# A change to a kernel

A Trainium2 kernel in Tile. Each change is traced through the code before it is run; then its result is given, and at the end why.

## The inputs

From the reference program:

~~~python
D_MODEL = 1024
BATCH = 1
SEQ = 512
DEPTH = 2
GRID_W = 64
CTX_LEN = 256
N_BRANCH = 4
BRANCH_W = 512
RW_HEADS = 8
RW_HEAD = 64
RW_C = RW_HEADS * RW_HEAD
RW_DECAY_LORA = 64
RW_ICLR_LORA = 64
RW_GN_EPS = 64e-5
RW_SHIFT_W = 3 * RW_C + RW_DECAY_LORA + RW_ICLR_LORA
CONV_CH = 512
CONV_K = 31
CONV_LN_EPS = 1e-5
WA_HEADS = 8
WA_KV_HEADS = 2
WA_HEAD = 64
WA_GROUP = WA_HEADS // WA_KV_HEADS
WINDOW = 128
BLOCK = 128
WA_SCALE = WA_HEAD ** -0.5
MLA_HEADS = 8
MLA_Q_RANK = 256
MLA_KV_RANK = 128
MLA_NOPE = 64
MLA_ROPE = 32
MLA_V = 64
MLA_SCALE = (MLA_NOPE + MLA_ROPE) ** -0.5
ROPE_BASE = 10000.0
NORM_EPS = 1e-6
IN_SPLITS = (
    ("rw", RW_SHIFT_W),
    ("cv_glu", 2 * CONV_CH),
    ("wa_q", WA_HEADS * WA_HEAD),
    ("wa_k", WA_KV_HEADS * WA_HEAD),
    ("wa_v", WA_KV_HEADS * WA_HEAD),
    ("mla_dq", MLA_Q_RANK),
    ("mla_dkv", MLA_KV_RANK),
    ("mla_kr", MLA_ROPE),
    ("z", N_BRANCH * BRANCH_W),
    ("gate", N_BRANCH * D_MODEL),
)
~~~

The reference program's inputs, by name, type and shape:

~~~text
x: float32 [1, 512, 1024]
c: float32 [1, 1024]
ctx: float32 [1, 256, 1024]
c_ctx: float32 [1024]
norm_w: float32 [2, 1024]
ada_w: float32 [2, 1024, 3072]
ada_b: float32 [2, 3072]
w_in: float32 [2, 1024, 10016]
rwkv_mu: float32 [2, 1664]
rwkv_w0: float32 [2, 2, 512]
rwkv_w_up: float32 [2, 2, 64, 512]
rwkv_a0: float32 [2, 2, 512]
rwkv_a_up: float32 [2, 2, 64, 512]
rwkv_k_k: float32 [2, 512]
rwkv_k_a: float32 [2, 512]
rwkv_r_k: float32 [2, 8, 64]
rwkv_gn_w: float32 [2, 512]
rwkv_gn_b: float32 [2, 512]
conv_w: float32 [2, 31, 512]
conv_b: float32 [2, 512]
conv_ln_w: float32 [2, 512]
conv_ln_b: float32 [2, 512]
attn_sink: float32 [2, 8]
mla_q_norm: float32 [2, 256]
mla_q_up: float32 [2, 256, 768]
mla_kv_norm: float32 [2, 128]
mla_kv_up: float32 [2, 128, 1024]
w_branch: float32 [2, 4, 512, 1024]
w_out: float32 [2, 1024, 1024]
final_norm_w: float32 [1024]
~~~

## The kernel

This version passes the check below. Parts that the changes do not touch are left out, as marked.

~~~python
import math
from contextlib import ExitStack
import numpy as np
import concourse.bass as bass
import concourse.tile as tile
from concourse import mybir
F32 = mybir.dt.float32
F32R = mybir.dt.float32r
BF16 = mybir.dt.bfloat16
AF = mybir.ActivationFunctionType
ALU = mybir.AluOpType
AX = mybir.AxisListType
PSUM = bass.MemoryType.PSUM
DRAM = bass.MemoryType.DRAM
D = 1024
KT = 8
TC, TX = 256, 512
TT_ = TC + TX
NL = 2
SEG_C, SEG_X = (0, TC), (TC, TT_)
C0 = math.exp(-0.5)
NCH = TT_ // 64
NCC = TC // 64
GT, GC, NG = 256, 4, 3
TILES = {}
def _tile_columns():
    cols = []
    def add(name, lst):
        TILES[name] = len(cols)
        cols.append(list(lst) + [-1] * (128 - len(lst)))
# ... lines 31 to 62 left out
def branch_rows(b, i):
    if b == 2:
        return list(range(64 * i, 64 * i + 64)) + list(range(64 * (4 + i), 64 * (4 + i) + 64))
    return list(range(128 * i, 128 * i + 128))
COLS = _tile_columns()
NT = len(COLS)
PAR = {}
def _par_layout():
    off = 0
    for name, n in (("nw", 8), ("adab", 24), ("mu", 13), ("w0", 8), ("a0", 8), ("kk", 4), ("ka", 4),
                    ("rk", 4), ("gnw", 4), ("gnb", 4), ("cb", 4), ("clw", 4), ("clb", 4), ("qn", 2),
                    ("kvn", 1), ("sink", 8), ("cw", 124), ("fnw", 8)):
        PAR[name] = (off, n)
        off += n
    return off
NPAR = _par_layout()
CST = {}
def _constants():
# ... lines 81 to 83 left out
    def add(name, a):
        nonlocal off
        CST[name] = (off, a.shape[1])
        parts.append(a.astype(f))
        off += a.shape[1]
# ... lines 89 to 92 left out
    add("mask", np.tile(np.concatenate([strict, incl], 1), (2, 1)))
    add("blk", np.kron(np.eye(2), np.ones((64, 64))))
    add("ones", np.ones((128, 128)))
    add("eye2", np.tile(np.eye(64), (2, 1)))
    add("scan", np.tile((np.arange(GT) % 64 != 0).astype(f)[None], (128, 1)))
    add("sel", (np.arange(128)[:, None] % 32 == np.arange(2)[None, :]).astype(f))
    return np.concatenate(parts, 1)
CONST = _constants()
NCONST = CONST.shape[1]
def _rope_tables():
# ... lines 103 to 105 left out
    def tab(q4):
        freqs = (np.float32(10000.0) ** (-np.arange(q4, dtype=f) / f(q4))).astype(f)
        cos, sin = np.zeros((4 * q4, TX), f), np.zeros((4 * q4, TX), f)
        for h in range(2):
            ang = pos[h][None, :] * freqs[:, None]
            for m in range(2):
                rows = slice(2 * q4 * h + q4 * m, 2 * q4 * h + q4 * (m + 1))
                cos[rows] = np.cos(ang)
                sin[rows] = np.sin(ang) * (-1 if m == 0 else 1)
        return cos, sin
# ... lines 116 to 125 left out
    return np.concatenate([np.tile(c, (2, 1)), np.tile(s, (2, 1)), m, rot, lo, hi], 1).astype(f)
ROPE = _rope_tables()
def pack(inp):
    f = np.float32
    A = {k: np.asarray(v) for k, v in inp.items()}
# ... lines 131 to 151 left out
    def put(name, a):
        o, n = PAR[name]
        par[:, :, o:o + n] = a.reshape(NL, n, 128).transpose(0, 2, 1)
# ... lines 155 to 169 left out
class Net:
    def __init__(self, es, tc, a, out, taps=None):
        self.es, self.tc, self.nc, self.a, self.out = es, tc, tc.nc, a, out
        self.taps = taps or {}
        self.uid = 0
        nc = self.nc
        self.cp = es.enter_context(tc.tile_pool(name="const", bufs=1))
        self.hp = es.enter_context(tc.tile_pool(name="hx", bufs=KT))
        self.wp = es.enter_context(tc.tile_pool(name="w", bufs=2))
        self.ps = es.enter_context(tc.tile_pool(name="ps", bufs=1, space=PSUM))
        self.dr = es.enter_context(tc.tile_pool(name="dr", bufs=1, space=DRAM))
        self.cst = self.cp.tile([128, NCONST], F32, name="cst")
        nc.sync.dma_start(self.cst, a["cst"])
    def n(self, s):
        self.uid += 1
        return f"{s}_{self.uid}"
    def c(self, name):
        o, n = CST[name]
        return self.cst[:, o:o + n]
    def pm(self, name, i=0, n=1):
        o, _ = PAR[name]
        return self.par[:, o + i:o + i + n]
    def pd(self, n=512):
        return self.ps.tile([128, n], F32, tag="d", name=self.n("d"), bufs=2)
    def pD(self, n):
        return self.psum("D", [128, 512], 4)[:, :n]
    def psum(self, tag, shape, bufs):
        return self.pp.tile(shape, F32, tag=tag, name=self.n(tag), bufs=bufs)
    def pA(self, shape):
        return self.psum("A", shape, 3)
    def pB(self, shape):
        return self.psum("B", shape, 1)
    def pE(self, shape):
        return self.psum("E", shape, 1)
    def pS(self):
        return self.psum("S", [128, 1024], 2)
    def pT(self, shape):
        return self.psum("T", shape, 1)
    def tap(self, name, ap):
        if name in self.taps:
            self.nc.sync.dma_start(self.taps[name], ap)
    def split_w(self, src, n=1024, pool=None, bufs=3, raws=None):
# ... lines 212 to 214 left out
        for o in range(0, n, 512):
            raw = (raws or self.wp).tile([128, 512], F32, tag="raw", name=self.n("raw"), bufs=3)
            hi = pool.tile([128, 512], F32R, tag="wh", name=self.n("wh"), bufs=bufs)
            lo = pool.tile([128, 512], F32R, tag="wl", name=self.n("wl"), bufs=bufs)
# ... lines 219 to 224 left out
    def mm3(self, ps, wh, wl, xh, xl, first, last):
        mm = self.nc.tensor.matmul
        mm(ps, lhsT=wh, rhs=xh, start=first, stop=False)
        mm(ps, lhsT=wh, rhs=xl, start=False, stop=False)
        mm(ps, lhsT=wl, rhs=xh, start=False, stop=last)
    def dense(self, w, xs, segs, psum=None):
        outs = []
        nk = len(xs)
        for s0, s1 in segs:
            ps = (psum or self.pd)(s1 - s0)
            outs.append(ps)
            for h, (wh, wl) in enumerate(w):
                for i in range(4):
                    k, c = 4 * h + i, slice(128 * i, 128 * i + 128)
                    self.mm3(ps, wh[:, c], wl[:, c], xs[k][0][:, s0:s1], xs[k][1][:, s0:s1], k == 0, k == nk - 1)
        return outs
    def proj(self, l, name, segs):
        if (name, segs) in self.begun:
            return self.begun.pop((name, segs))
        return self.dense(self.split_w(self.a["w_in"][l, TILES[name]]), self.hx, segs)
    def begin(self, l, pool):
        names = ("wa", "k0", "v0")
        self.urgent = BP[l]
        ws = [self.split_w(self.a["w_in"][l, TILES[nm]], pool=pool, bufs=6, raws=pool if l else None) for nm in names]
        self.urgent = 0
        for seg in (SEG_C, SEG_X):
            for nm, w in zip(names, ws):
                psum = None if seg == SEG_X and nm != "wa" else self.pD
                self.begun[nm, (seg,)] = self.dense(w, self.hx, (seg,), psum)
    def silu_c(self, xp):
        nc, cp = self.nc, self.cp
        cT = xp.tile([128, 16], F32, name="cT")
        nc.sync.dma_start(cT, self.a["cT"])
        th = xp.tile([128, 16], F32, name="cth")
        nc.scalar.activation(th, cT, AF.Tanh, scale=0.5)
        nc.vector.tensor_scalar(out=th, in0=th, scalar1=0.5, scalar2=0.5, op0=ALU.mult, op1=ALU.add)
        self.sc = cp.tile([128, KT, 32], F32, name="silc")
        nc.vector.memset(self.sc, 0.0)
        nc.vector.tensor_tensor(out=self.sc[:, :, 0:2], in0=cT.rearrange("p (k j) -> p k j", j=2),
                                in1=th.rearrange("p (k j) -> p k j", j=2), op=ALU.mult)
    def ada(self, pool, bufs, psum, l, fts, mod, par):
        nc = self.nc
        m = min(2, len(fts))
        for g in range(0, len(fts), m):
            bank = psum([128, 130 * m])
            ps, pm = bank[:, :128 * m], bank[:, 128 * m:]
            for x, ft in enumerate(fts[g:g + m]):
                for h in range(2):
                    raw = pool.tile([128, 512], F32, tag="araw", name=self.n("ada"), bufs=bufs)
# ... lines 274 to 277 left out
            s = pool.tile([128, 128 * m], F32, tag="adas", name=self.n("adas"), bufs=min(bufs, 2))
# ... lines 279 to 285 left out
    def ada_later(self, n=1):
        for _ in range(min(n, len(self.later))):
            self.ada(self.gp, 1, self.pT, *self.later.pop(0))
    def layer_params(self, l):
        nc, cp = self.nc, self.cp
        par = cp.tile([128, NPAR], F32, tag="par", name=f"par{l}", bufs=2)
        nc.sync.dma_start(par, self.a["par"][l])
        mod = cp.tile([128, 24, 2], F32, tag="mod", name=f"mod{l}", bufs=2)
        return par, mod
    def derived(self):
        nc = self.nc
        d = self.cp.tile([128, 64], F32, tag="dpar", name=self.n("dpar"), bufs=1)
        self.dp = {}
        off = 0
        for name, src, m, b in (("mu1", "mu", -1.0, 1.0), ("muh", "mu", 0.5, 0.0), ("w0h", "w0", 0.5, 0.0),
                                ("a0h", "a0", 0.5, 0.0), ("ka1", "ka", -0.5, 1.0), ("kah", "ka", 0.5, 0.0)):
            n = PAR[src][1]
            nc.vector.tensor_scalar(out=d[:, off:off + n], in0=self.pm(src, 0, n), scalar1=m, scalar2=b,
                                    op0=ALU.mult, op1=ALU.add)
            self.dp[name] = d[:, off:off + n]
            off += n
    def rstd(self, out, ps, scale, eps):
        nc = self.nc
        nc.vector.tensor_scalar(out=out, in0=ps, scalar1=scale, scalar2=eps, op0=ALU.mult, op1=ALU.add)
        nc.scalar.activation(out, out, AF.Sqrt)
        for i in range(0, out.shape[-1], 128):
            nc.vector.reciprocal(out[:, i:i + 128], out[:, i:i + 128])
    def norm_mod(self, pool, j, xt, sums):
        nc = self.nc
        if j == 0:
            self.modA = self.cp.tile([128, KT, 2], F32, tag="modA", name=self.n("modA"), bufs=1)
            self.hx = [(self.hp.tile([128, TT_], F32R, tag="hxh", name=self.n("hxh")),
                        self.hp.tile([128, TT_], F32R, tag="hxl", name=self.n("hxl"))) for k in range(KT)]
        A = self.modA
        s0, s1 = (SEG_C, SEG_X)[j]
        n = s1 - s0
        rs = pool.tile([128, n], F32, tag=f"rs{j}", name=self.n("rs"), bufs=1)
        self.rstd(rs, sums, 1.0 / D, 1e-6)
        for k in range(KT):
            hi, lo = self.hx[k]
            sh = self.mod[:, k, j:j + 1]
            if j == 0:
                nc.vector.scalar_tensor_tensor(out=A[:, k], in0=self.mod[:, 8 + k, :], scalar=1.0,
                                               in1=self.pm("nw", k, 1).to_broadcast([128, 2]),
                                               op0=ALU.add, op1=ALU.mult)
            t = pool.tile([128, n], F32, tag=f"hxt{j}", name=self.n("hxt"), bufs=3)
            nc.vector.scalar_tensor_tensor(out=t, in0=xt[k][:, s0:s1], scalar=A[:, k, j:j + 1],
                                           in1=rs, op0=ALU.mult, op1=ALU.mult)
            nc.scalar.activation(hi[:, s0:s1], t, AF.Identity, bias=sh)
            nc.vector.scalar_tensor_tensor(out=lo[:, s0:s1], in0=t, scalar=sh,
                                           in1=hi[:, s0:s1].bitcast(F32), op0=ALU.add, op1=ALU.subtract)
    def shift_mix(self, rp, ps, m, o):
        nc = self.nc
        n = o.shape[-1]
        f = rp.tile([128, TX + 2], F32, tag="f", name=self.n("f"), bufs=FB)
        nc.gpsimd.memset(f[:, 0:n + 2:n + 1], 0.0)
        nc.scalar.copy(f[:, 1:1 + n], ps)
        nc.gpsimd.tensor_tensor(out=o, in0=f[:, 0:n], in1=f[:, 2:2 + n], op=ALU.add)
        nc.scalar.activation(f[:, 1:1 + n], f[:, 1:1 + n], AF.Identity, scale=self.dp["mu1"][:, m:m + 1])
        nc.vector.scalar_tensor_tensor(out=o, in0=o, scalar=self.dp["muh"][:, m:m + 1],
                                       in1=f[:, 1:1 + n], op0=ALU.mult, op1=ALU.add)
    def rwkv(self, l, rp):
        nc = self.nc
        self.last = l == NL - 1
        both = (SEG_C, SEG_X)
        early = (("f", TX + 2, FB), ("stg", TX, STG), ("cu", TX + 30, 1), ("cacc", TX, 1), ("wa", TT_, 1))
        for tag, n, bufs in (("KB", 1024, 4), ("KR", 1024, 4), ("v2", 512, 4), ("KBt", 512, 2), ("VU", 512, 2),
                             ("X0", 256, 2), ("Xc", 128, 2), ("M", 128, 3), ("MD", 128, 2), ("o0", 256, 1),
                             ("o1", 512, 1), ("gsq", 256, 1)) + (early if l else ()) + (("G", 1024, 7),):
            rp.tile([128, n], F32, tag=tag, name=self.n(tag), bufs=bufs)
        self.TM = rp.tile([128, 2 * NCH, 64], F32, tag="TM", name=self.n("TM"), bufs=1)
        right = ExitStack()
        self.rq = rq = right.enter_context(self.tc.tile_pool(name=f"q{l}", bufs=1, side="right", reuse_waits="tile"))
        for tag, n, bufs in (("wup", 256, 1), ("k", GT, 1), ("v", GT, 1), ("r", GT, 1), ("tmp", GT, 4), ("kk", GT, 1),
                             ("th", GT, 1), ("kd", GT, 2), ("B", 1024, 1)):
            rq.tile([128, n], F32, tag=tag, name=self.n(tag), bufs=bufs)
        wa = rp.tile([128, TT_], F32, tag="wa", name=self.n("wa"), bufs=1)
        self.rkv = {}
        def lora(segs):
            for ps, (s0, s1) in zip(self.proj(l, "wa", segs), segs):
                self.shift_mix(rp, ps, 12, wa[:, s0:s1])
                nc.scalar.activation(wa[0:64, s0:s1], wa[0:64, s0:s1], AF.Tanh)
        units = self.side_units(l, rp)
        def fill(n):
            for _ in range(min(n, len(units))):
                units.pop(0)()
        for segs in ((SEG_C,), (SEG_X,)):
            lora(segs)
            self.rwkv_proj(l, rp, 0, "kv", segs)
        if not self.last:
            self.rwkv_proj(l, rp, 0, "r", both)
        else:
            self.rwkv_proj(l, rp, 0, "r", (SEG_X,))
        self.urgent = 1
        st = self.rwkv_state(l, rp, 0)
        for g in range(NG):
            self.rwkv_prep(rp, g, wa, st)
        self.rwkv_gram(rp, st)
        self.rwkv_factors(st, *self.rwkv_inverse(rp, st))
        self.rwkv_proj(l, rp, 1)
        fill(FILL[0])
        for p in range(4):
            nxt = None
            if p < 3:
                nxt = self.rwkv_state(l, rp, p + 1)
                self.rwkv_prep(rp, 0, wa, nxt)
            for c in (0, 2, 4, 6):
                self.rwkv_chunk(rp, st, c)
            if nxt:
                for g in range(1, NG):
                    self.rwkv_prep(rp, g, wa, nxt)
            self.rwkv_chunk(rp, st, 8)
            if nxt:
                self.rwkv_gram(rp, nxt)
                diag = self.rwkv_inverse(rp, nxt)
            self.rwkv_chunk(rp, st, 10)
            if nxt:
                self.rwkv_factors(nxt, *diag)
            if p == 2:
                right.close()
                self.window_inputs(l)
            self.rwkv_post(rp, p, st)
            if p == 3:
                self.window_rope()
            if p < 2:
                self.rwkv_proj(l, rp, p + 2)
            fill(FILL[p + 1])
            st = nxt
        fill(len(units))
    def rwkv_proj(self, l, rp, p, names="kvr", segs=(SEG_C, SEG_X)):
        nc = self.nc
        for nm in names:
            sg = (SEG_X,) if self.last and nm == "r" else segs
            if (nm, p) not in self.rkv:
                self.rkv[nm, p] = self.dr.tile([128, TT_], F32, tag=f"{nm}mix", name=self.n(f"{nm}mix"), bufs=4)
            for ps, (s0, s1) in zip(self.proj(l, f"{nm}{p}", sg), sg):
                t = self.stage(rp, s1 - s0)
                self.shift_mix(rp, ps, 4 * "rkv".index(nm) + p, t)
                nc.sync.dma_start(self.rkv[nm, p][:, s0:s1], t)
    def stage(self, rp, n):
        return rp.tile([128, TX], F32, tag="stg", name=self.n("stg"), bufs=STG)[:, :n]
    def rwkv_state(self, l, rp, p):
        nc = self.nc
        st = {"p": p, "KB": {}, "KR": {}, "v2": {}, "M": None, "o": {}, "c": None}
        st["wup"] = self.rq.tile([128, 2, 128], F32, tag="wup", name=self.n("wup"), bufs=1)
        nc.sync.dma_start(st["wup"], self.a["w_up"][l].rearrange("p (d c) -> p d c", d=2)[:, :, 128 * p:128 * p + 128])
        st["Dl"] = rp.tile([128, 2, NCH], F32, tag="Dl", name=self.n("Dl"), bufs=2)
        st["bon"] = self.dr.tile([128, TT_], F32, tag="bon", name=self.n("bon"), bufs=2)
        return st
    def rwkv_prep(self, rp, g, wa, st):
        nc = self.nc
        p = st["p"]
        s0, s1 = GT * g, GT * g + GT
        n = GT
        readout = not (self.last and g == 0)
        for x in ((0,) if g == 0 else (1, 2) if g == 1 else ()):
            st["KB"][x] = rp.tile([128, 2, GC, 2, 64], F32, tag="KB", name=self.n("KB"), bufs=4)
            st["KR"][x] = rp.tile([128, GC, 2, 2, 64], F32, tag="KR", name=self.n("KR"), bufs=4)
            st["v2"][x] = rp.tile([128, GC, 2, 64], F32, tag="v2", name=self.n("v2"), bufs=4)
        dest = (g, (0, 2, 1)[g])
        ch = lambda ap: ap.rearrange("p (c t) -> p c t", t=64)
        T = lambda nm, tag="tmp", bufs=4: self.rq.tile([128, GT], F32, tag=tag, name=self.n(nm), bufs=bufs)
        V, S, P = nc.vector, nc.scalar, nc.gpsimd
        col = lambda nm, i: self.pm(nm, i)
        dcol = lambda nm, i: self.dp[nm][:, i:i + 1]
        Dl = st["Dl"]
        k, v, r = T("k", "k", 1), T("v", "v", 1), T("r", "r", 1)
        nc.sync.dma_start(k, self.rkv["k", p][:, s0:s1])
        nc.sync.dma_start(v, self.rkv["v", p][:, s0:s1])
        if readout:
            nc.sync.dma_start(r, self.rkv["r", p][:, s0:s1])
        P.tensor_copy(st["v2"][dest[0]][:, :, 1, :], ch(v))
        S.copy(st["v2"][dest[1]][:, :, 0, :], ch(v)[:, ::-1, ::-1])
        sq = T("sq")
        S.activation(sq, k, AF.Square, scale=col("kk", p))
        ps = self.pE([128, n])
        nc.tensor.matmul(ps, lhsT=self.c("blk"), rhs=sq, start=True, stop=True)
        kk = T("kk", "kk", 1)
        V.tensor_scalar(out=kk, in0=ps, scalar1=1e-24, scalar2=None, op0=ALU.max)
        V.reciprocal(kk, kk)
        V.scalar_tensor_tensor(out=kk, in0=k, scalar=col("kk", p), in1=kk, op0=ALU.mult, op1=ALU.mult)
        kds = []
        for d in range(2):
            rv = (lambda ap: ap) if d == 0 else (lambda ap: ap[:, ::-1])
            KB, KR, c0 = st["KB"][dest[d]], st["KR"][dest[d]], GC * dest[d]
            dc = 4 * d + p
            ps = self.pE([128, n])
            nc.tensor.matmul(ps, lhsT=st["wup"][64:128, d], rhs=wa[64:128, s0:s1],
                             start=True, stop=True)
            th = T("th", "th", 1)
            S.activation(th, ps, AF.Tanh, bias=dcol("a0h", dc), scale=0.5)
            kd = T("kd", "kd", 2)
            S.activation(kd, th, AF.Identity, bias=dcol("ka1", p), scale=dcol("kah", p))
            P.tensor_tensor(out=kd, in0=kd, in1=k, op=ALU.mult)
            kds.append(kd)
            V.scalar_tensor_tensor(out=th, in0=th, scalar=1.0, in1=kk, op0=ALU.add, op1=ALU.mult)
            ps = self.pE([128, n])
            nc.tensor.matmul(ps, lhsT=st["wup"][0:64, d], rhs=wa[0:64, s0:s1],
                             start=True, stop=True)
            lw = T("lw")
            S.activation(rv(lw), ps, AF.Tanh, bias=dcol("w0h", dc), scale=0.5)
            V.tensor_scalar(out=lw, in0=lw, scalar1=-0.5 * C0, scalar2=-0.5 * C0, op0=ALU.mult, op1=ALU.add)
            L = T("L")
            V.tensor_tensor_scan(out=L, data0=self.c("scan"), data1=lw, initial=0.0, op0=ALU.mult, op1=ALU.add)
            E = self.rq.tile([128, GC, 65], F32, tag="E", name=self.n("E"), bufs=1)
            P.memset(E[:, :, 0:1], 1.0)
            S.activation(E[:, :, 1:65], ch(L), AF.Exp)
            S.activation(lw, L, AF.Exp, scale=-1.0)
            en = lw
            V.tensor_copy(Dl[:, d, c0:c0 + GC], E[:, :, 64])
            xk, xb = (1, 0) if d == 0 else (0, 1)
            V.scalar_tensor_tensor(out=KR[:, :, 0, d, :], in0=ch(rv(k)), scalar=col("kk", p), in1=E[:, :, 0:64],
                                   op0=ALU.mult, op1=ALU.mult)
            if readout:
                V.tensor_tensor(out=KR[:, :, 1, d, :], in0=ch(rv(r)), in1=E[:, :, 1:65], op=ALU.mult)
            V.tensor_tensor(out=KB[:, d, :, xk, :], in0=ch(rv(kd)), in1=ch(en), op=ALU.mult)
            V.scalar_tensor_tensor(out=KB[:, d, :, xb, :], in0=ch(rv(th)), scalar=0.5, in1=ch(en),
                                   op0=ALU.mult, op1=ALU.mult)
        if readout:
            P.tensor_tensor(out=kds[0], in0=kds[0], in1=kds[1], op=ALU.add)
            V.scalar_tensor_tensor(out=kds[0], in0=r, scalar=col("rk", p), in1=kds[0], op0=ALU.mult, op1=ALU.mult)
            ps = self.pE([128, n])
            nc.tensor.matmul(ps, lhsT=self.c("blk"), rhs=kds[0], start=True, stop=True)
            bv = T("bv")
            V.tensor_tensor(out=bv, in0=v, in1=ps, op=ALU.mult)
            nc.sync.dma_start(st["bon"][:, s0:s1], bv)
    def rwkv_gram(self, rp, st):
        nc = self.nc
        mask = self.c("mask")
        st["G"] = []
        for c in range(0, NCH, 2):
            x, cl = c // GC, c % GC
            KB, KR = st["KB"][x], st["KR"][x]
            w = 64 if (self.last and x == 0) else 128
            G = rp.tile([128, 2, 2, 2, 128], F32, tag="G", name=self.n("G"), bufs=NCH // 2 + 1)
            st["G"].append(G)
            pss = [self.pA([128, 2, 2, 128]) for j in range(2)]
            for i in range(2):
                for d in range(2):
                    for j in range(2):
                        rows = slice(64 * j, 64 * j + 64)
                        nc.tensor.matmul(pss[j][:, i, d, :w],
                                         lhsT=KB[rows, d, cl + i].rearrange("p a b -> p (a b)"),
                                         rhs=KR[rows, cl + i, 0:w // 64, d, :],
                                         start=True, stop=True)
            for j, ps in enumerate(pss):
                nc.vector.tensor_tensor(out=G[:, j, :, :, :w].rearrange("p i d w -> p (i d) w"),
                                        in0=ps[:, :, :, :w].rearrange("p i d w -> p (i d) w"),
                                        in1=mask[:, :w].unsqueeze(1).to_broadcast([128, 4, w]), op=ALU.mult)
    def rwkv_inverse(self, rp, st):
        nc = self.nc
        V, S, P = nc.vector, nc.scalar, nc.gpsimd
        Gs = st["G"]
        nb = 2 * NCH
        T = lambda nm, tag: self.rq.tile([128, 32, 32], F32, tag=tag, name=self.n(nm), bufs=1)
        AT, B, X = T("AT", "AT"), T("B", "B"), T("X", "X")
        P.memset(AT[:, :, nb:32], 0.0)
        for x, G in enumerate(Gs):
            for d in range(2):
                for h in range(2):
                    b = slice(64 * d + 32 * h, 64 * d + 32 * h + 32)
                    S.copy(AT[b, :, 4 * x:4 * x + 4].rearrange("p t q -> p q t"),
                           G.rearrange("p j i d t -> p (j i) d t")[b, :, d, 32 * h:32 * h + 32])
        flat = lambda t: t.rearrange("p a b -> p (a b)")
        V.transpose(out=flat(B), in_=flat(AT))
        P.memset(X, 0.0)
        P.memset(flat(X)[:, ::33], 1.0)
        tmp = self.rq.tile([128, 256], F32, tag="Xt", name=self.n("Xt"), bufs=1)
        for t in range(31, 0, -1):
            w = 32 - t
            tv = tmp[:, :t * w].rearrange("p (s c) -> p s c", c=w)
            V.tensor_tensor(out=tv, in0=B[:, t, 0:t].unsqueeze(2).to_broadcast([128, t, w]),
                            in1=X[:, t:t + 1, t:32].to_broadcast([128, t, w]), op=ALU.mult)
            V.tensor_tensor(out=X[:, 0:t, t:32], in0=X[:, 0:t, t:32], in1=tv, op=ALU.subtract)
        U, TA = T("U", "AT"), T("TA", "B")
        V.transpose(out=TA.rearrange("p q s -> p s q"), in_=X)
        V.transpose(out=U.rearrange("p q t -> p t q"), in_=X.rearrange("p s t -> p t s"))
        return U, TA
    def rwkv_factors(self, st, U, TA):
        nc = self.nc
        S, P = nc.scalar, nc.gpsimd
        TM, nb = self.TM, 2 * NCH
        Y = self.rq.tile([128, 32, 32], F32, tag="X", name=self.n("Y"), bufs=1)
        Gq = [G.rearrange("p j i d t -> p (j i) d t") for G in st["G"]]
        pss = []
        for q0, q1 in ((0, 16), (16, 24)):
            ps = self.pA([128, q1 - q0, 32])
            for q in range(q0, q1):
                for d in range(2):
                    a, b = slice(64 * d, 64 * d + 32), slice(64 * d + 32, 64 * d + 64)
                    nc.tensor.matmul(ps[b, q - q0, :], lhsT=Gq[q // 4][a, q % 4, d, 32:64], rhs=TA[a, q, :],
                                     start=True, stop=True)
            for d in range(2):
                b = slice(64 * d + 32, 64 * d + 64)
                S.copy(Y[b, q0:q1, :], ps[b])
            ps = self.pA([128, q1 - q0, 32])
            for q in range(q0, q1):
                for d in range(2):
                    a, b = slice(64 * d, 64 * d + 32), slice(64 * d + 32, 64 * d + 64)
                    nc.tensor.matmul(ps[a, q - q0, :], lhsT=Y[b, q, :], rhs=U[b, q, :], start=True, stop=True)
            pss.append((q0, q1, ps))
        for d in range(2):
# ... lines 588 to 596 left out
    def rwkv_chunk(self, rp, st, c):
        cur = st["c"] or self.chunk_front(rp, st, c)
        st["c"] = self.chunk_front(rp, st, c + 2) if c + 2 < NCH else None
        self.chunk_back(rp, st, c, *cur)
    def chunk_front(self, rp, st, c):
# ... lines 602 to 605 left out
        g, cl = c // GC, c % GC
        KB, v2, G = st["KB"][g], st["v2"][g], st["G"][c // 2]
        T = lambda nm, shape, bufs=2: rp.tile(shape, F32, tag=nm, name=self.n(nm), bufs=bufs)
        psa = self.pA([128, 2, 2, 128])
        psb = self.pA([128, 2, 2, 2, 64])
        for i in range(2):
            for d in range(2):
                nc.tensor.transpose(psa[:, i, d], KB[:, d, cl + i].rearrange("p a b -> p (a b)"), ident)
        for i in range(2):
            nc.tensor.transpose(psb[:, 0, i].rearrange("p a b -> p (a b)"),
                                v2[:, cl + i].rearrange("p a b -> p (a b)"), ident)
        KBt = T("KBt", [128, 2, 2, 2, 64])
        VU = T("VU", [128, 2, 2, 2, 64])
# ... lines 619 to 630 left out
    def chunk_back(self, rp, st, c, KBt, VU, X0):
# ... lines 632 to 634 left out
        g, cl = c // GC, c % GC
        KR, G, TM, Dl = st["KR"][g], st["G"][c // 2], self.TM, st["Dl"]
        T = lambda nm, shape, bufs=2: rp.tile(shape, F32, tag=nm, name=self.n(nm), bufs=bufs)
        read = not (self.last and g == 0)
        Ms = []
        for i in range(2):
            M = st["M"]
            Ms.append(M)
            D = Dl[:, :, c + i:c + i + 1]
# ... lines 644 to 646 left out
            X = X0[:, i]
            if M is not None:
                for j in range(2):
                    for d in range(2):
                        mm(z[half[d], j], lhsT=KR[half[j], cl + i, 0, d, :], rhs=M[half[j], d], start=True, stop=True)
                X = T("Xc", [128, 2, 64])
                V.tensor_tensor(out=X, in0=X0[:, i], in1=z, op=ALU.subtract)
# ... lines 654 to 668 left out
            MD = T("MD", [128, 2, 64])
            P.tensor_tensor(out=MD, in0=M, in1=D.to_broadcast([128, 2, 64]), op=ALU.mult)
            for d in range(2):
                V.scalar_tensor_tensor(out=M2[:, d], in0=q[:, d], scalar=D[:, d], in1=MD[:, d],
                                       op0=ALU.mult, op1=ALU.add)
        if not read:
            return
        po = self.pA([128, 2, 2, 64])
        with tc.manual_schedule(engines={mybir.EngineType.PE}):
            for i in range(2):
                m0 = Ms[i]
                for d in range(2):
                    for j in range(2):
                        mm(po[half[j], d, i], lhsT=VU[:, d, i, j], rhs=G[:, j, i, d, 64:128],
                           start=True, stop=m0 is None)
                    if m0 is not None:
                        for j in range(2):
                            mm(po[half[j], d, i], lhsT=m0[half[j], d], rhs=KR[half[j], cl + i, 1, d, :],
                               start=False, stop=True)
        sg, e0, e1 = (0, 0, NCC) if g == 0 else (1, NCC, NCH)
        if c == e0:
            st["o"][sg] = rp.tile([128, 64 * (e1 - e0)], F32, tag=f"o{sg}", name=self.n("o"), bufs=1)
# ... lines 691 to 699 left out
    def rwkv_post(self, rp, p, st):
        nc = self.nc
        V, S = nc.vector, nc.scalar
        for g in range(1 if self.last else 0, NG):
# ... lines 704 to 710 left out
            sq = rp.tile([128, n], F32, tag="gsq", name=self.n("gsq"), bufs=1)
# ... lines 712 to 719 left out
            bv = rp.tile([128, n], F32, tag="gsq", name=self.n("bl"), bufs=1)
# ... lines 721 to 723 left out
    def side_units(self, l, rp):
        nc = self.nc
        V, S = nc.vector, nc.scalar
# ... lines 727 to 729 left out
        def store(name, t, s0, s1):
            if name not in self.sp:
                self.sp[name] = self.dr.tile([128, TT_], F32, tag="sp" + name, name=self.n("sp" + name), bufs=1)
            nc.sync.dma_start(self.sp[name][:, s0:s1], t)
        def plain(name, segs):
            for ps, (s0, s1) in zip(self.proj(l, name, segs), segs):
                t = self.stage(rp, s1 - s0)
                S.copy(t, ps)
                store(name, t, s0, s1)
        def glu(i):
            ts = []
            for ps, (s0, s1) in zip(self.proj(l, f"gb{i}", full), full):
                ts.append(self.stage(rp, s1 - s0))
                S.activation(ts[-1], ps, AF.Tanh, scale=0.5)
            for t, ps, (s0, s1) in zip(ts, self.proj(l, f"ga{i}", full), full):
                V.scalar_tensor_tensor(out=t, in0=t, scalar=1.0, in1=ps, op0=ALU.add, op1=ALU.mult)
                store(f"u{i}", t, s0, s1)
            self.conv_taps(l, rp, i)
        def gate(b, i):
            for ps, (s0, s1) in zip(self.proj(l, f"z{b}{i}", full), full):
                t = self.stage(rp, s1 - s0)
                S.activation(t, ps, AF.Tanh, scale=0.5)
                V.scalar_tensor_tensor(out=t, in0=t, scalar=1.0, in1=ps, op0=ALU.add, op1=ALU.mult)
                store(f"z{b}{i}", t, s0, s1)
        def mix(b, f):
            for ps, (s0, s1) in zip(self.proj(l, f"g{b}{f}", full), full):
                t = self.stage(rp, s1 - s0)
                S.activation(t, ps, AF.Tanh, scale=0.5)
                store(f"g{b}{f}", t, s0, s1)
# ... lines 759 to 764 left out
    def conv_taps(self, l, rp, i):
        nc, tc = self.nc, self.tc
        V, S = nc.vector, nc.scalar
        with tc.high_priority(-1000000):
            self.cv[i] = self.dr.tile([128, TT_], F32, tag=f"cv{i}", name=self.n("cv"), bufs=1)
            for s0, s1 in (SEG_C, SEG_X) if l < NL - 1 else (SEG_X,):
                n = s1 - s0
                u = rp.tile([128, TX + 30], F32, tag="cu", name=self.n("cu"), bufs=1)
# ... lines 773 to 775 left out
                acc = rp.tile([128, TX], F32, tag="cacc", name=self.n("cacc"), bufs=1)[:, :n]
# ... lines 777 to 783 left out
    def conv_norm(self, l, cp):
        nc = self.nc
        V, S = nc.vector, nc.scalar
        segs = (SEG_X, SEG_C) if l < NL - 1 else (SEG_X,)
        ln = self.cp.tile([128, 8], F32, tag="lnh", name=self.n("lnh"), bufs=1)
# ... lines 789 to 791 left out
        for s0, s1 in segs:
            n = s1 - s0
            xs = []
            for i in range(4):
                x = cp.tile([128, TX], F32, tag="cx", name=self.n("cx"), bufs=4)[:, :n]
# ... lines 797 to 803 left out
            for i in range(4):
                V.scalar_tensor_tensor(out=xs[i], in0=ps, scalar=-1.0 / 512, in1=xs[i], op0=ALU.mult, op1=ALU.add)
                sq = cp.tile([128, TX], F32, tag="ctmp", name=self.n("csq"), bufs=1)[:, :n]
                S.activation(sq, xs[i], AF.Square)
                nc.tensor.matmul(pv, lhsT=self.c("ones"), rhs=sq, start=i == 0, stop=i == 3)
            r = cp.tile([128, TX], F32, tag="crs", name=self.n("crs"), bufs=1)[:, :n]
# ... lines 810 to 812 left out
            for i in range(4):
# ... lines 814 to 816 left out
                th = cp.tile([128, TX], F32, tag="ctmp", name=self.n("cth"), bufs=1)[:, :n]
# ... lines 818 to 820 left out
    def softmax(self, ap, rows, scale, sink=None):
        nc = self.nc
        V, S = nc.vector, nc.scalar
        n = len(rows)
        st = ap.tile([128, 6, 4], F32, tag="st", name=self.n("st"), bufs=3)
        m, nm, tot, e = st[:, 0], st[:, 1], st[:, 2], st[:, 3]
        for i, (scores, P) in enumerate(rows):
            ps = scores()
            V.tensor_reduce(out=m[:, i:i + 1], in_=ps, axis=AX.X, op=ALU.max)
            if sink is None:
                V.tensor_scalar(out=nm[:, i:i + 1], in0=m[:, i:i + 1], scalar1=-scale, scalar2=None, op0=ALU.mult)
            else:
                V.tensor_scalar(out=nm[:, i:i + 1], in0=m[:, i:i + 1], scalar1=sink[1][:, i:i + 1], scalar2=-scale,
                                op0=ALU.max, op1=ALU.mult)
            S.activation(P, ps, AF.Exp, bias=nm[:, i:i + 1], scale=scale, accum_out=tot[:, i:i + 1])
        if sink is not None:
            V.tensor_tensor(out=e[:, :n], in0=sink[0], in1=nm[:, :n], op=ALU.add)
            S.activation(e[:, :n], e[:, :n], AF.Exp)
            V.tensor_tensor(out=tot[:, :n], in0=tot[:, :n], in1=e[:, :n], op=ALU.add)
# ... lines 840 to 842 left out
    def pt_copy(self, out, in_):
        self.alt = getattr(self, "alt", 0) + 1
        if self.alt % 2:
            self.nc.scalar.copy(out, in_)
        else:
            self.nc.vector.tensor_copy(out, in_)
    def window_inputs(self, l):
        nc = self.nc
        self.wr = ExitStack()
        self.wq = ap = self.wr.enter_context(self.tc.tile_pool(name=f"wq{l}", bufs=1, side="right", reuse_waits="tile"))
        self.rt = ap.tile([128, 2 * TX + 384], F32, tag="rope", name=self.n("rope"), bufs=1)
        nc.sync.dma_start(self.rt[:, :2 * TX], self.a["rope"][:, :2 * TX])
        nc.sync.dma_start(self.rt[:, 2 * TX:], self.a["rope"][:, 3 * TX:])
        self.ak = ap.tile([128, TT_], F32, tag="ak", name=self.n("ak"), bufs=1)
        nc.sync.dma_start(self.ak, self.sp["ak"])
        self.aq = self.window_queries(TC, TT_)
        self.av = ap.tile([128, TT_], F32, tag="av", name=self.n("av"), bufs=1)
        nc.sync.dma_start(self.av, self.sp["av"])
    def window_queries(self, s0, s1):
        qs = []
        for i in range(4):
            q = self.wq.tile([128, TX], F32, tag="aq", name=self.n("aq"), bufs=4)[:, :s1 - s0]
            self.nc.sync.dma_start(q, self.sp[f"q{i}"][:, s0:s1])
            qs.append(q)
        return qs
    def window_rope(self):
# ... lines 869 to 871 left out
        self.mk = mk = self.wq.tile([128, 3, 128], BF16, tag="wmask", name=self.n("wmask"), bufs=1)
        nc.vector.tensor_copy(mk[:, 0:2], rt[:, 2 * TX + 128:].rearrange("p (a b) -> p a b", a=2))
        nc.vector.tensor_copy(mk[:, 2], self.c("ident"))
        for x in [self.ak[:, TC:]] + self.aq:
            ps = self.pE([128, TX])
            nc.tensor.matmul(ps, lhsT=rot, rhs=x, start=True, stop=True)
            t = self.wq.tile([128, TX], F32, tag="rtmp", name=self.n("rtmp"), bufs=1)
# ... lines 879 to 881 left out
    def window(self, l, ap):
        nc = self.nc
        V, S, P_ = nc.vector, nc.scalar, nc.gpsimd
# ... lines 885 to 888 left out
        sk8 = self.cp.tile([128, 8], F32, tag="sk8", name=self.n("sk8"), bufs=1)
        V.tensor_scalar(out=sk8, in0=self.pm("sink", 0, 8), scalar1=8.0, scalar2=None, op0=ALU.mult)
        vt = ap.tile([128, 6, 128], F32, tag="avt", name=self.n("avt"), bufs=1)
# ... lines 892 to 913 left out
        def readout(Ps, kblocks, kv, acc, dst):
            rows = slice(64 * kv, 64 * kv + 64)
            for x, kb in enumerate(kblocks):
# ... lines 917 to 919 left out
                PT = ap.tile([128, 512], F32, tag="aPT", name=self.n("aPT"), bufs=2)
# ... lines 921 to 923 left out
            if kv:
                st = ap.tile([128, 4, 128], F32, tag="aO", name=self.n("aO"), bufs=1)
                S.copy(st, acc)
                nc.sync.dma_start(dst, st)
        for seg in full[::-1]:
# ... lines 929 to 932 left out
            for b in range(nb):
# ... lines 934 to 936 left out
                for kv in range(2):
                    rows = slice(64 * kv, 64 * kv + 64)
                    Ps = [ap.tile([128, 640], F32, tag="aP", name=self.n("aP"), bufs=8)[:, :128 * len(kblocks)]
# ... lines 940 to 946 left out
                    if pending:
                        readout(*pending.pop())
                        self.ada_later(2)
                    acc = self.pE([128, 4, 128]) if kv == 0 else acc
                    pending.append((Ps, kblocks, kv, acc, self.y[2][:, :, s0 + 128 * b:s0 + 128 * b + 128]))
        readout(*pending.pop())
    def hilo(self, pool, src, tag, rows=128, bufs=1):
        n = src.shape[-1]
        hi = pool.tile([128, n], F32R, tag=tag + "h", name=self.n(tag + "h"), bufs=bufs)
        lo = pool.tile([128, n], F32R, tag=tag + "l", name=self.n(tag + "l"), bufs=bufs)
        self.nc.scalar.copy(hi[:rows], src)
        self.nc.vector.tensor_tensor(out=lo[:rows], in0=src, in1=hi[:rows].bitcast(F32), op=ALU.subtract)
        return hi, lo
    def mla(self, l, ap):
        nc = self.nc
        V, S, P_ = nc.vector, nc.scalar, nc.gpsimd
# ... lines 963 to 965 left out
        rp = ap.tile([128, TX], F32, tag="rope", name=self.n("ropem"), bufs=1)
        nc.sync.dma_start(rp, self.a["rope"][:, 2 * TX:3 * TX])
        def load(name, s0, s1, tag):
            t = ap.tile([128, s1 - s0], F32, tag=tag, name=self.n(name), bufs=1)
            nc.sync.dma_start(t, self.sp[name][:, s0:s1])
            return t
        def weights(src, tag):
            w = ap.tile([128, src.shape[-1]], F32, tag="mPT", name=self.n("mw"), bufs=2)
            nc.sync.dma_start(w, src)
            return self.hilo(ap, w, tag)
        def normed(names, s0, s1, par):
            xs = [load(nm, s0, s1, tag) for nm, tag in zip(names, ("mqh", "mql"))]
            n = s1 - s0
            r = ap.tile([128, n], F32, tag="mO", name=self.n("mrs"), bufs=1)
            ps = self.pS()[:, :n]
            for i, x in enumerate(xs):
                sq = ap.tile([128, n], F32, tag="mtmp", name=self.n("msq"), bufs=1)
# ... lines 983 to 990 left out
        ckh = ap.tile([128, TT_], F32R, tag="ckh", name=self.n("ckh"), bufs=1)
        ckl = ap.tile([128, TT_], F32R, tag="ckl", name=self.n("ckl"), bufs=1)
        for s0, s1 in both:
# ... lines 994 to 996 left out
        vt = ap.tile([128, 6, 512], F32, tag="mvt", name=self.n("mvt"), bufs=1)
# ... lines 998 to 1003 left out
        Kh = ap.tile([128, TT_], F32R, tag="mKh", name=self.n("mKh"), bufs=1)
        Kl = ap.tile([128, TT_], F32R, tag="mKl", name=self.n("mKl"), bufs=1)
        rr = slice(64, 96)
        kr = load("kr", TC, TT_, "mqh")
        t = ap.tile([128, TX], F32, tag="mtmp", name=self.n("mt"), bufs=1)
# ... lines 1009 to 1017 left out
        def readout(Ps, h, nb, nk, s0, s1):
# ... lines 1019 to 1021 left out
            for kb in range(nk):
# ... lines 1023 to 1025 left out
                PT = ap.tile([128, n], F32, tag="mPT", name=self.n("mPT"), bufs=2)
# ... lines 1027 to 1029 left out
            st = ap.tile([128, n], F32, tag="mO", name=self.n("mO"), bufs=1)
            S.copy(st[rows], acc[rows])
            nc.sync.dma_start(self.y[3][rows, h // 2, s0:s1], st[rows])
        for s0, s1 in full[::-1]:
# ... lines 1034 to 1039 left out
            for hp in range(4):
                qw = weights(self.a["q_up"][l][:, 512 * hp:512 * hp + 512], "mw")
                kuh, kul = weights(self.a["kv_up"][l][:, 128 * hp:128 * hp + 128], "mku")
                for hh in range(2):
# ... lines 1044 to 1056 left out
                    qf = ap.tile([128, n], F32, tag="mtmp", name=self.n("mqf"), bufs=1)
# ... lines 1058 to 1065 left out
                    def scores(b):
                        bs = slice(128 * b, 128 * b + 128)
                        ps = self.pS()
                        for k0 in range(0, t1, 512):
                            k1 = min(k0 + 512, t1)
                            self.mm3(ps[:, k0:k1], qh[0:96, bs], ql[0:96, bs], Kh[0:96, k0:k1], Kl[0:96, k0:k1], True, True)
                        return ps[:, :t1]
                    Ps = []
                    for b in range(nb):
                        P = ap.tile([128, TT_], F32, tag="mP", name=self.n("mP"), bufs=7)[:, :t1]
                        self.softmax(ap, [(lambda: scores(b), P)], MLA_SCALE)
                        Ps.append(P)
                        if b == nb - 2 and pending:
                            readout(*pending.pop())
                            self.ada_later()
                    pending.append((Ps, h, nb, nk, s0, s1))
        readout(*pending.pop())
    def merge(self, l, mp, gp, order, nmp, nxt):
        nc = self.nc
        V, S, P_ = nc.vector, nc.scalar, nc.gpsimd
# ... lines 1086 to 1089 left out
        ep = es.enter_context(self.tc.tile_pool(name=f"e{l}", bufs=1, reuse_waits="tile"))
        for n, b in enumerate(order):
            up, nb = ((gp, 1), (ep, 2))[n // 3]
            us = []
            for i in range(4):
                y = up.tile([128, TT_], F32, tag="yl", name=self.n("yl"), bufs=nb)
                nc.sync.dma_start(y[:, t0:t1], self.y[b][:, i, t0:t1])
                zt = up.tile([128, TT_], F32, tag="zt", name=self.n("zt"), bufs=nb)
                nc.sync.dma_start(zt[:, t0:t1], self.sp[f"z{b}{i}"][:, t0:t1])
                V.tensor_tensor(out=zt[:, t0:t1], in0=zt[:, t0:t1], in1=y[:, t0:t1], op=ALU.mult)
                uh = up.tile([128, TT_], F32R, tag="uh", name=self.n("uh"), bufs=4)
                ul = up.tile([128, TT_], F32R, tag="ul", name=self.n("ul"), bufs=4)
# ... lines 1102 to 1104 left out
            for f in range(8):
                th = gp.tile([128, TT_], F32, tag="gt", name=self.n("gt"), bufs=2)
# ... lines 1107 to 1113 left out
                if first:
                    m[f] = mp.tile([128, TT_], F32, tag="m", name=self.n("m"), bufs=8)
                for ps, (s0, s1) in zip(self.dense(w, us, segs), segs):
                    o = m[f] if first else th
                    V.scalar_tensor_tensor(out=o[:, s0:s1], in0=th[:, s0:s1], scalar=1.0, in1=ps,
                                           op0=ALU.add, op1=ALU.mult)
                if not first:
                    V.tensor_tensor(out=m[f][:, t0:t1], in0=m[f][:, t0:t1], in1=th[:, t0:t1], op=ALU.add)
        es.close()
        last = l == NL - 1
        op = es.enter_context(self.tc.tile_pool(name=f"o{l}", bufs=1, reuse_waits="tile"))
        if not last:
            self.pp = nmp.enter_context(self.tc.tile_pool(name=f"ps0{l + 1}", bufs=1, space=PSUM, reuse_waits="tile"))
            self.np = nmp.enter_context(self.tc.tile_pool(name=f"nm{l + 1}", bufs=1, side="right", reuse_waits="tile"))
            for tag in ("wh", "wl"):
                self.np.tile([128, 512], F32R, tag=tag, name=self.n(tag), bufs=6)
        ms = []
        for f in range(8):
            pool, th, tl, nb = (self.hp, "hxh", "hxl", None) if last else (gp, "uh", "ul", 4) if f < 4 else (op, "mh", "ml", 4)
            hi = pool.tile([128, TT_], F32R, tag=th, name=self.n("mh"), bufs=nb)
            lo = pool.tile([128, TT_], F32R, tag=tl, name=self.n("ml"), bufs=nb)
# ... lines 1135 to 1137 left out
        g = self.cp.tile([128, 8, 2], F32, tag="g4", name=self.n("g4"), bufs=1)
# ... lines 1139 to 1143 left out
        acc = gp.tile([128, TT_], F32, tag="zt", name=self.n("sqs"), bufs=1)
        sums = {h: self.pr.tile([128, h[1] - h[0]], F32, tag=f"R{i}", name=self.n("R"), bufs=1)
                for i, h in enumerate(parts)}
        for f, sg in steps:
            u0, u1 = sg[0][0], sg[-1][1]
            x = op.tile([128, TT_], F32, tag="xr", name=self.n("xr"), bufs=2)
            nc.sync.dma_start(x[:, u0:u1], self.x_res[f][:, u0:u1])
            if xn[f] is None:
                xn[f] = mp.tile([128, TT_], F32, tag="m", name=self.n("xn"), bufs=8)
            o = xn[f]
            if not last or f < 4:
                w = self.split_w(self.a["w_out"][l, f])
            else:
                if f not in kept:
                    kept[f] = self.split_w(self.a["w_out"][l, f], pool=op, bufs=8)
                w = kept[f]
# ... lines 1160 to 1162 left out
            sq = acc if f == 0 else gp.tile([128, TT_], F32, tag="gt", name=self.n("sq"), bufs=2)
            for s0, s1 in sg:
# ... lines 1165 to 1167 left out
                if f >= 6:
                    nc.tensor.matmul(sums[s0, s1], lhsT=self.c("ones"), rhs=(acc if f == 6 else sq)[:, s0:s1],
                                     start=f == 6, stop=f == 7)
            if f == 7 and last:
                self.final_norm(op, xn, sums[sg[0]], *sg[0])
            elif f == 7:
# ... lines 1174 to 1177 left out
    def final_norm(self, pool, xn, ps, s0, s1):
        nc = self.nc
        n = s1 - s0
        y = pool.tile([128, KT, n], F32, tag="fy", name=self.n("fy"), bufs=2)
        for k in range(KT):
            nc.scalar.activation(y[:, k], xn[k][:, s0:s1], AF.Identity, scale=self.pm("fnw", k))
        rs = pool.tile([128, n], F32, tag="frs", name=self.n("frs"), bufs=2)
# ... lines 1185 to 1191 left out
    def run(self):
        nc, tc, a = self.nc, self.tc, self.a
        self.y = [self.dr.tile([128, 4, TT_], F32, name=f"y{b}") for b in range(4)]
        xt, held = [], ExitStack()
        xp = held.enter_context(tc.tile_pool(name="x0", bufs=1))
        self.silu_c(xp)
        for k in range(KT):
            t = xp.tile([128, TT_], F32, name=f"x{k}")
# ... lines 1200 to 1206 left out
        pp = held.enter_context(tc.tile_pool(name="ps0", bufs=1, space=PSUM, reuse_waits="tile"))
# ... lines 1208 to 1211 left out
        acc = xp.tile([128, TT_], F32, name="sqs")
        nc.scalar.activation(acc, xt[0], AF.Square)
        for k in range(1, KT):
            sq = xp.tile([128, TT_], F32, tag="sq", name=self.n("sq"), bufs=2)
# ... lines 1216 to 1218 left out
        for ps, (s0, s1) in zip(sums, (SEG_C, SEG_X)):
# ... lines 1220 to 1222 left out
        pool = nmp.enter_context(tc.tile_pool(name="nm0", bufs=1, reuse_waits="tile"))
        for j in range(2):
            self.norm_mod(pool, j, xt, sums[j])
        for l in range(NL):
# ... lines 1227 to 1230 left out
            with tc.tile_pool(name=f"p1{l}", bufs=4, reuse_waits="tile") as rp, \
                    tc.tile_pool(name=f"ps1{l}", bufs=1, space=PSUM, reuse_waits="tile") as self.pp:
# ... lines 1233 to 1239 left out
            mp = held.enter_context(tc.tile_pool(name=f"m{l}", bufs=1, reuse_waits="tile"))
            with tc.tile_pool(name=f"g{l}", bufs=1, reuse_waits="tile") as gp:
                self.gp = gp
                with tc.tile_pool(name=f"ps2{l}", bufs=1, space=PSUM, reuse_waits="tile") as self.pp:
                    with tc.tile_pool(name=f"w{l}", bufs=1, reuse_waits="tile") as ap:
                        self.window(l, ap)
                    self.wr.close()
                    with tc.tile_pool(name=f"l{l}", bufs=1, reuse_waits="tile") as ap:
                        self.mla(l, ap)
                for b in range(4):
                    self.tap(f"y{l}{b}", self.y[b])
                assert not self.later
                self.pr = held.enter_context(tc.tile_pool(name=f"psr{l}", bufs=1, space=PSUM, reuse_waits="tile"))
                xt = self.merge(l, mp, gp, (0, 1, 2, 3), nmp, nxt)
                pool = self.np
            if l < NL - 1:
                x1 = self.dr.tile([KT, 128, TT_], F32, name="x1")
# ... lines 1257 to 1260 left out
CONV_AT = 3
BP = (1, 0)
WARM = 8
PRIO = (0, 1000000)
FB, STG = 2, 2
FILL = (4, 4, 5, 7, 10)
AHEAD = tuple([(2, 7 - i) for i in range(n)] for n in (2, 8))
WA_SCALE = 64 ** -0.5
MLA_SCALE = 96 ** -0.5
def kernel(**inputs):
# ... lines 1271 to 1274 left out
    aps = {k: nc.dram_tensor(f"in_{k}", v.shape, mybir.dt.from_np(v.dtype), kind="ExternalInput").ap()
           for k, v in arrays.items()}
    out = nc.dram_tensor("out_y", (KT, 128, TX), F32, kind="ExternalOutput").ap()
# ... lines 1278 to 1283 left out
~~~

## The check

Each version is built for the chip and then run in the instruction-level simulator with its race detector on. The run must end, and the outputs must be finite and agree with the reference within bounds. A version can fail by a data race, a semaphore race, a deadlock, NaN or inf, wrong values, a read of memory that it has not written, or a refusal by the build. The simulator fills memory that was never written with NaN and refuses most reads of bytes that still belong to an earlier tile. Tile gives a tile its slot at its first write; tiles of one tag take their slots in the order in which the code first writes them, while other ready work may be reordered; a deadlock over slots is found when the kernel is built.

## Change 1, to the kernel above

~~~diff
--- before.py
+++ after.py
@@ -416,12 +416,18 @@
         nc = self.nc
         for nm in names:
             sg = (SEG_X,) if self.last and nm == "r" else segs
-            if (nm, p) not in self.rkv:
+            if (nm, p) in self.rkv:
+                pass
+            elif p == 0:
+                tag = "KR" if nm == "r" else "KB"
+                self.rkv[nm, p] = rp.tile([128, 1024], F32, tag=tag, name=self.n(nm), bufs=4)
+            else:
                 self.rkv[nm, p] = self.dr.tile([128, TT_], F32, tag=f"{nm}mix", name=self.n(f"{nm}mix"), bufs=4)
             for ps, (s0, s1) in zip(self.proj(l, f"{nm}{p}", sg), sg):
-                t = self.stage(rp, s1 - s0)
+                t = self.stage(rp, s1 - s0) if p else self.rkv[nm, p][:, s0:s1]
                 self.shift_mix(rp, ps, 4 * "rkv".index(nm) + p, t)
-                nc.sync.dma_start(self.rkv[nm, p][:, s0:s1], t)
+                if p:
+                    nc.sync.dma_start(self.rkv[nm, p][:, s0:s1], t)
     def stage(self, rp, n):
         return rp.tile([128, TX], F32, tag="stg", name=self.n("stg"), bufs=STG)[:, :n]
     def rwkv_state(self, l, rp, p):
@@ -449,11 +455,14 @@
         col = lambda nm, i: self.pm(nm, i)
         dcol = lambda nm, i: self.dp[nm][:, i:i + 1]
         Dl = st["Dl"]
-        k, v, r = T("k", "k", 1), T("v", "v", 1), T("r", "r", 1)
-        nc.sync.dma_start(k, self.rkv["k", p][:, s0:s1])
-        nc.sync.dma_start(v, self.rkv["v", p][:, s0:s1])
-        if readout:
-            nc.sync.dma_start(r, self.rkv["r", p][:, s0:s1])
+        if p == 0:
+            k, v, r = (self.rkv[nm, p][:, s0:s1] for nm in "kvr")
+        else:
+            k, v, r = T("k", "k", 1), T("v", "v", 1), T("r", "r", 1)
+            nc.sync.dma_start(k, self.rkv["k", p][:, s0:s1])
+            nc.sync.dma_start(v, self.rkv["v", p][:, s0:s1])
+            if readout:
+                nc.sync.dma_start(r, self.rkv["r", p][:, s0:s1])
         P.tensor_copy(st["v2"][dest[0]][:, :, 1, :], ch(v))
         S.copy(st["v2"][dest[1]][:, :, 0, :], ch(v)[:, ::-1, ::-1])
         sq = T("sq")
~~~

### Trace

1. Hunks in order.
   - `rwkv_proj`, allocation. For `p == 0`, `self.rkv[nm, 0]` becomes an SBUF tile `[128, 1024]`. It has tag `KB` for k and v and tag `KR` for r, `bufs=4`, from `rp`. For other p it stays a DRAM tile.
   - `rwkv_proj`, body. For p = 0, `t` is `self.rkv[nm, p][:, s0:s1]`, `shift_mix` writes there, and the `stg` tile and the store are skipped.
   - `rwkv_prep`. For p = 0, `k, v, r` are slices of those SBUF tiles. The `rq` tiles `k`, `v`, `r` and three loads are skipped. For p > 0 nothing changes.

2. Names and bytes. `lora` and `rwkv_proj(l, rp, 0, "kv", segs)` run for `(SEG_C,)` and then `(SEG_X,)`. On the first trip `("k", 0)` is absent, so the `elif p == 0` arm makes the tile; on the second trip the `pass` arm keeps it. `shift_mix` writes columns 0:256, then 256:768. In prep, `GT * g` gives 0:256, 256:512 and 512:768, so every k and v column read has a writer under the same key.

   For r in layer 0 `both` is projected, giving 0:768. In the last layer only 256:768 is written. There `readout = not (self.last and g == 0)` is false for g = 0, and both uses of r stand under `if readout:`. No unwritten r column is read.

3. Operands. In `shift_mix` the output `o` is written by `nc.gpsimd.tensor_tensor` and then by `nc.vector.scalar_tensor_tensor`. Both targets are SBUF and fp32, as the `stg` slice was, and no PSUM operand reaches GpSimd. The views `ch(v)[:, ::-1, ::-1]`, `ch(rv(k))` and `S.activation(sq, k, ...)` take 256 contiguous fp32 columns of a 128-partition tile, the same shape as the former `k`. `[128, 1024]` is 4096 bytes per partition, and `KB` as `[128, 2, GC, 2, 64]` with `GC = 4` is 1024 elements too. The tag does not grow, so space raises no issue.

4. Slots of tag `KB`. The early `rp.tile(...)` calls that size the tags write nothing, and a slot comes at the first write, so the four slots start free. Is four enough for what now lives together? First writes in code order:
   - k0: slot one, by `shift_mix` on SEG_C.
   - v0: slot two, the same way.
   - State 0, g = 0: `dest = (g, (0, 2, 1)[g])` is (0, 0). KB[0] takes slot three.
   - g = 1: tiles 1 and 2 are made, `dest` is (1, 2). With d = 0 the first write goes to KB[1], slot four.
   - g = 1, d = 1: `KB, KR, c0 = st["KB"][dest[d]], ...` picks KB[2]. That is a fifth live tile of a four-slot tag.

   So `V.tensor_tensor(out=KB[:, d, :, xk, :], in0=ch(rv(kd)), in1=ch(en), op=ALU.mult)` at g = 1, d = 1 has to wait for one of k0, v0, KB[0], KB[1] to be released.

5. Which of the four can be released? KB[0] and KB[1] are read by `rwkv_gram`, which is called after the whole loop `for g in range(NG): self.rwkv_prep(rp, g, wa, st)`. They are also read by `chunk_front` in `nc.tensor.transpose(psa[:, i, d], KB[:, d, cl + i]...)`. KB[1] is further written at g = 2, d = 1. Could gram on chunk 0 free KB[0] early? `chunk_front` reads it as well, and the chunks follow from `rwkv_factors`, which uses the inverse of all of `st["G"]`, including the grams of x = 2, which read KB[2]. KB[0] is out.

   The remaining candidates are k0 and v0, whose last readers are at g = 2, since a release waits for every accessor of the tile.

6. Can the g = 2 readers run while the g = 1, d = 1 write of KB[2] is held? Scheduling may reorder ready work, so the data and slot dependencies decide.
   - k0 at g = 2, d = 0 is read by `P.tensor_tensor(out=kd, in0=kd, in1=k, op=ALU.mult)`. Its `kd` comes from `S.activation(kd, th, AF.Identity, ...)`, whose `th` is written by `S.activation(th, ps, AF.Tanh, bias=dcol("a0h", dc), scale=0.5)`.
   - That `th` is `T("th", "th", 1)`: one slot. It needs the release of the `th` of g = 1, d = 1.
   - That earlier `th` is read by `V.scalar_tensor_tensor(out=KB[:, d, :, xb, :], in0=ch(rv(th)), scalar=0.5, ...)` at g = 1, d = 1, and this writes KB[2].
   - KB[2] has no slot until k0 or v0 is released.

   The k0 path therefore closes on itself: KB[2] slot, k0 release, kd multiply of g = 2, th of g = 2, th release of g = 1, write into KB[2].

7. Does v0 offer a way out? Its copies into `v2` at g = 2 are free to go, `v2` having four slots for three tiles. Its last reader is `V.tensor_tensor(out=bv, in0=v, in1=ps, op=ALU.mult)` under `readout`, which is true at g = 2 in both layers. That `ps` is the `blk` matmul over `kds[0]`, which is the sum of `kds[0]` and `kds[1]` of g = 2, and both come from `th` of g = 2. The same one-slot `th` holds it back, so no order of the ready work frees v0 either.

8. Tag `KR`, by the same count: r0, KR[0], KR[1], KR[2] make four live tiles in four slots. In the last layer r0 is also one tile. Pair 1's first KR waits until r0 is released after g = 2 of pair 0, which by itself would be satisfiable. The `KR` part closes on its own.

9. Ordering of the new SBUF accesses. The former store-and-load pair went through DRAM; now `shift_mix` writes on GpSimd and VectorE, and prep reads on all three compute engines. Tile tracks the accesses of one tile and puts in the semaphores, so no unordered access is visible there. The left-out part of `chunk_front` and the other left-out lines do not enter the cycle of steps 6 and 7.

10. Weighing. One fault was found, and it holds on every schedule: five tiles with tag `KB` are needed alive in four slots, and the one that must go cannot go before the fifth is written. It appears in layer 0 at pair 0, before any value could be compared. A deadlock over slots is found when the kernel is built, so the expected failure is a cycle reported by the build, with no numeric result reached.

Verdict before the run: it deadlocks (chance of passing: 3 in 100).

### Result

The version deadlocked.

~~~text
DeadlockException: Deadlock detected!
Tile wup_395_2408 (needed by I-2409, InstDMACopy from kernel.py::437) is waiting for a slot of tag 'wup' of pool 'q0' (bufs=1); all of that tag's slots are held by wup_162_840.
Tile dpar_3027_16183 (needed by I-16184, InstTensorScalarPtr from kernel.py::303) is waiting for a slot of tag 'dpar' of pool 'const' (bufs=1); all of that tag's slots are held by dpar_94_496.
Tile sk8_4373_23195 (needed by I-23196, InstTensorScalarPtr from kernel.py::899) is waiting for a slot of tag 'sk8' of pool 'const' (bufs=1); all of that tag's slots are held by sk8_1496_8708.
Tile lnh_4413_23408 (needed by I-23409, InstTensorScalarPtr from kernel.py::799) is waiting for a slot of tag 'lnh' of pool 'const' (bufs=1); all of that tag's slots are held by lnh_1544_8955.
Tile A_242_1089 (needed by I-1091, InstMatmult from kernel.py::536) is waiting for a slot of tag 'A' of pool 'ps10' (bufs=3); all of that tag's slots are held by A_238_1075, A_239_1076, A_241_1088.
Tile KB_190_915 (needed by I-974, InstTensorTensor from kernel.py::510) is waiting for a slot of tag 'KB' of pool 'p10' (bufs=4); all of that tag's slots are held by KB_165_844, KB_187_912, k_144_732, v_146_739.
Tile E_228_1032 (needed by I-1033, InstMemset from kernel.py::500) is waiting for a slot of tag 'E' of pool 'q0' (bufs=1); all of that tag's slots are held by E_221_1008.
Tile k_490_2860 (needed by I-2863, InstDMACopy from kernel.py::462) is waiting for a slot of tag 'k' of pool 'q0' (bufs=1); all of that tag's slots are held by k_401_2415.
Tile E_218_1001 (needed by I-1002, InstMatmult from kernel.py::492) is waiting for a slot of tag 'E' of pool 'ps10' (bufs=1); all of that tag's slots are held by E_215_993.
Tile th_216_995 (needed by I-996, InstActivation from kernel.py::485) is waiting for a slot of tag 'th' of pool 'q0' (bufs=1); all of that tag's slots are held by th_204_954.
[cut]
~~~

## Trying a fix

Steps 4 to 7 found this fault: KB_190_915 waits while KB_165_844, KB_187_912, k_144_732 and v_146_739 hold all four slots; th_216_995 behind th_204_954 closes the loop. One holder must leave `KB`; `G` has seven 1024-column slots, idle until `rwkv_gram`, so v fits there.

~~~diff
--- before.py
+++ after.py
@@ -420,6 +420,6 @@
                 pass
             elif p == 0:
-                tag = "KR" if nm == "r" else "KB"
-                self.rkv[nm, p] = rp.tile([128, 1024], F32, tag=tag, name=self.n(nm), bufs=4)
+                tag, bufs = {"k": ("KB", 4), "v": ("G", NCH // 2 + 1), "r": ("KR", 4)}[nm]
+                self.rkv[nm, p] = rp.tile([128, 1024], F32, tag=tag, name=self.n(nm), bufs=bufs)
             else:
                 self.rkv[nm, p] = self.dr.tile([128, TT_], F32, tag=f"{nm}mix", name=self.n(f"{nm}mix"), bufs=4)
~~~

`KB` then holds k and three state tiles, four in four slots. `G` holds v and six gram tiles; v's last reader, in prep at g = 2, precedes every gram in code order, so no wait points forward. No tag grows. The remaining risk is the earlier first write of a `G` slot, over bytes of older pools that left-out lines may use; those uses likely stand earlier in the code, so a pass is expected. Chance of passing: 88 in 100.

The patched version passed the check.

The run confirms that `KB` with four tiles and `G` with v and six gram tiles complete without a deadlock and with right values; it was not run on a chip. The patch cures the fault and gives up no part of the change. "One holder must leave `KB`" is too strong: `bufs=5` would break the cycle too, if space allowed. The forecast's word on older pools' uses was a guess at left-out lines.

## Why change 1 failed

The rule that decides it: a tile takes its slot at its first write, as the check states, and holds it until every accessor is done. If all holders of a tag have readers that depend on the waiting write, no order of the ready work helps. Before the change, k and v of pair 0 lived in DRAM tiles, and `KB` held only state tiles, three to a pair in four slots.

On a chip. The build stops while the instructions are being ordered, so no program exists and nothing reaches a chip.

The trace in hindsight. Step 5 rightly rules `KB[0]` out, but its reason is wrong as a data dependency: the transposes of `KB[0]` in `chunk_front` do not use the result of `rwkv_factors`. What holds them back is tag `A`, whose tiles are first written in code order: the message shows `A_242_1089` waiting on `A_238_1075`, `A_239_1076` and `A_241_1088`, by uid count all tiles of `rwkv_gram` on `KB[1]`, and the transposes need later tiles of that tag. Steps 4 to 7 decided it: the count of five, the write at g = 1, d = 1, and the one-slot `th`. Step 8's count for `KR`, r0 plus three state tiles in four slots, is borne out by the patched version, which keeps r there. Step 9 set aside left-out lines of `chunk_front`; the cycle does not need them. The build of the failing version stopped before its new SBUF accesses were simulated; the patched version keeps k, v and r of pair 0 in SBUF, and its run bears out the step's finding on ordering.

To carry over. When a long-lived tile is moved into a tag shared with others, count the tiles alive at each first write against `bufs`, and follow the last reader of each holder through one-slot tags to see whether it can run before that write.
